# A change to a kernel

A Trainium2 kernel in raw Bass. Each change is traced through the code before it is run; then its result is given, and at the end why.

## The inputs

From the reference program:

~~~python
D_MODEL = 1024
BATCH = 1
SEQ = 256
DEPTH = 2
HEAD_DIM = 64
ROPE_THETA = 10000.0
EPS = 1e-6
Q_BLOCK = 128
A_HEADS = 4
IDX_HEADS = 8
IDX_DIM = 32
TOPK_MAX = 256
B_HEADS = 4
B_NOPE = 64
B_ROPE = 32
B_V = 64
B_Q_RANK = 256
B_KV_RANK = 128
C_HEADS = 8
C_KV_HEADS = 2
WINDOW = 128
D_FF = 2816
N_EXPERTS = 8
TOP_K = 2
EXPERT_FF = 3584
MOE_BLOCK = 256
N_DENSE = (DEPTH + 1) // 2
N_MOE = DEPTH // 2
IN_SIZES = (A_HEADS * HEAD_DIM, HEAD_DIM, HEAD_DIM,
            IDX_HEADS * IDX_DIM, IDX_DIM, IDX_HEADS,
            B_Q_RANK, B_KV_RANK, B_ROPE,
            C_HEADS * HEAD_DIM, C_KV_HEADS * HEAD_DIM, C_KV_HEADS * HEAD_DIM,
            3 * D_MODEL)
D_IN = sum(IN_SIZES)
kernel_name = 'hybrid_dsa_mla_swa_gated_moe'
~~~

The reference program's inputs, by name, type and shape:

~~~text
x: float32 [1, 256, 1024]
positions: int32 [1, 256]
attn_norm_g: float32 [2, 1024]
w_in: float32 [2, 1024, 4936]
a_q_norm_g: float32 [2, 64]
a_k_norm_g: float32 [2, 64]
b_cq_norm_g: float32 [2, 256]
b_ckv_norm_g: float32 [2, 128]
b_w_uq: float32 [2, 256, 384]
b_w_ukv: float32 [2, 128, 512]
b_qn_g: float32 [2, 64]
b_qr_g: float32 [2, 32]
b_kn_g: float32 [2, 64]
b_kr_g: float32 [2, 32]
c_q_norm_g: float32 [2, 64]
c_k_norm_g: float32 [2, 64]
c_sinks: float32 [2, 8]
w_a_out: float32 [2, 256, 1024]
w_b_out: float32 [2, 256, 1024]
w_c_out: float32 [2, 512, 1024]
w_o: float32 [2, 1024, 1024]
ffn_norm_g: float32 [2, 1024]
ffn_w1: float32 [1, 1024, 2816]
ffn_w3: float32 [1, 1024, 2816]
ffn_w2: float32 [1, 2816, 1024]
router_w: float32 [1, 1024, 8]
moe_w1: float32 [1, 8, 1024, 3584]
moe_w3: float32 [1, 8, 1024, 3584]
moe_w2: float32 [1, 8, 3584, 1024]
~~~

## The kernel

This version passes the check below. Parts that the changes do not touch are left out, as marked.

~~~python
from contextlib import ExitStack
import numpy as np
import concourse.bass as bass
from concourse import mybir
F32 = mybir.dt.float32
F32R = mybir.dt.float32r
I32 = mybir.dt.int32
U32 = mybir.dt.uint32
ALU = mybir.AluOpType
ACT = mybir.ActivationFunctionType
AX_X = mybir.AxisListType.X
P = 128
D_MODEL, SEQ, DEPTH = 1024, 256, 2
T = SEQ // P
# ... lines 15 to 17 left out
A_HEADS, B_HEADS, C_HEADS, C_KV = 4, 4, 8, 2
# ... lines 19 to 22 left out
COL, ATT = {}, 0
for _name, _size in SIZES.items():
    COL[_name] = ATT
    ATT += _size
W = 512
ATT_GROUPS = [(g * W, min(W, ATT - g * W)) for g in range(-(-ATT // W))]
GATE_GROUPS = 3 * D_MODEL // W
GATE_ORDER = [4, 5, 2, 3, 0, 1]
# ... lines 31 to 34 left out
E_RAW, E_PARTS = 7, 3
E_GROUPS = E_FF // W
# ... lines 37 to 44 left out
class BankRing:
    def __init__(self, taken_by):
        self.taken_by, self.order, self.index, self.highs = taken_by, [], {}, {}
    def add(self, name, reader):
        self.index[name] = len(self.order)
        if reader == "both":
            self.highs[name] = len(self.highs) + 1
            reader = "dve"
        self.order.append(reader)
    def no(self, name):
        return self.index[name] + 1
    def bank(self, name):
        return self.index[name] % 4
# ... lines 58 to 62 left out
    def taken(self, name):
        return self.count(self.index[name])
# ... lines 65 to 67 left out
def plan_units(w):
    units = []
# ... lines 70 to 96 left out
def hybrid_layers(nc, w, out, stop=None):
    with ExitStack() as ctx:
        def sb(name, shape, dt=F32):
# ... lines 100 to 106 stand in the diff
        tables_ready = sem("tables_ready")
        mla_loaded = sem("mla_loaded")
        raw_loaded = [sem(f"raw_loaded{i}") for i in range(RAW)]
        e_raw_loaded = [sem(f"expert_raw_loaded{i}") for i in range(E_RAW)]
        high_split, e_high_split = sem("high_split_by_pool"), sem("expert_high_split_by_act")
        low_split = dict(pool=sem("low_split_by_pool"), dve=sem("low_split_by_dve"))
        unit_used = sem("unit_used")
        acc_ready, aux_ready = sem("acc_ready"), sem("aux_ready")
        acc_taken = dict(act=sem("acc_taken_by_act"), dve=sem("acc_taken_by_dve"))
        aux_taken = dict(act=sem("aux_taken_by_act"), dve=sem("aux_taken_by_dve"))
        high_taken = sem("high_taken_by_act")
        gates_ready = sem("gates_ready")
        pool_step = sem("pool_step")
        masks_ready = sem("masks_ready")
        dve_step = sem("dve_step")
        angles_ready = sem("angles_ready")
        trig_ready = sem("trig_ready")
        normed = sem("normed")
        lowrank_ready = sem("lowrank_ready")
        roped_a = sem("roped_a")
        roped_c = sem("roped_c")
        mla_heads_ready = sem("mla_heads_ready")
        relu_used = sem("relu_used")
        logits_ready = sem("logits_ready")
        probs_ready = sem("probs_ready")
# ... lines 132 to 137 stand in the diff
        acc_bank = [ctx.enter_context(nc.psum_tensor(f"acc{i}", [P, W], F32)) for i in range(4)]
        aux_bank = [ctx.enter_context(nc.psum_tensor(f"aux{i}", [P, W], F32)) for i in range(4)]
        x_sb = sb("x_sb", [P, T, D_MODEL])
        xn = sb("xn", [P, T, D_MODEL])
# ... lines 142 to 144 left out
        iota8, iota_slot = sb("iota8", [P, 8]), sb("iota_slot", [P, P])
# ... lines 146 to 150 left out
        def lay(name, shape, dt=F32):
            return phases.enter_context(nc.sbuf_tensor(name, shape, dt))
# ... lines 153 to 166 left out
        def mix(name, shape, dt=F32):
            return scratch.enter_context(nc.sbuf_tensor(name, shape, dt))
        proj = mix("proj", [P, T, ATT])
        gates = mix("gates", [P, T, 3 * D_MODEL])
        swing = mix("swing", [P, 1280])
        logit = mix("logit", [P, 2, 4, SEQ])
# ... lines 173 to 179 stand in the diff
        kc2, ka2, ik4 = mix("kc2", [P, T, C_KV, P]), mix("ka2", [P, T, P]), mix("ik4", [P, T, P])
        qb, kvb = mix("qb", [P, T, 384]), mix("kvb", [P, T, 512])
        kcat = mix("kcat", [P, T, B_HEADS, 96])
        selmask = mix("selmask", [P, T, SEQ])
        ang = mix("ang", [P, 4, T, 32])
        merged = proj[:, :, COL["iq"]:COL["iq"] + D_MODEL]
        score = proj[:, :, COL["cq"]:COL["cq"] + SEQ]
        start_of = gates[:, :, :].rearrange("p t n -> p (t n)")
        gain_rows = start_of[0:64, 0:P]
        trig = start_of[:, P:P + 2 * T * 32].rearrange("p (a t d) -> p a t d", a=2, t=T)
        freq, pos_f = start_of[:, 256:288], start_of[:, 288:290]
        pos_i = mix("pos_i", [P, T], I32)
# ... lines 192 to 199 left out
        ffTl = ffn.enter_context(nc.sbuf_tensor("ffTl", [P, FF_CHUNKS, SEQ], F32R))
# ... lines 201 to 208 left out
        ridxf = sb("ridxf", [P, T, 8])
        gate2, onehot = sb("gate2", [P, T, 2]), sb("onehot", [P, T, 2, 8])
        chosen, gated = sb("chosen", [P, T, 8]), sb("gated", [P, T, 9])
# ... lines 212 to 220 left out
        acc, aux = BankRing(acc_taken), BankRing(aux_taken)
# ... lines 222 to 245 left out
        for l in range(DEPTH):
            for i in range(4):
                aux.add(("h", l, i), "both")
            for n in ("ika", "iq", "qa", "cq", "ckv"):
                aux.add((n, l), "act")
# ... lines 251 to 261 stand in the diff
                        aux.add(("lg", l, s, i), "dve")
                if s == 6:
# ... lines 264 to 289 left out
        E_ACC = ["act", "dve"] * E_GROUPS + ["act", "act"]
        HT = [0, 5] + list(range(7, 7 + E_GROUPS - 2))
        CB, PG = [1, 2, 3, 4], 6
# ... lines 293 to 296 left out
        units = plan_units(w)
# ... lines 298 to 302 left out
        def parts(name):
            n, shape = unit_no[name], shape_of[name]
# ... lines 305 to 311 stand in the diff
        def arrived(name):
            return low_done(unit_no[name])
# ... lines 314 to 323 left out
        for j, (_, n) in enumerate(FF_GROUPS):
# ... lines 325 to 337 left out
        def e_released(u, it):
            if u in E_OWN:
                return unit_used, it * len(E_OWN) + (OWN0 + E_OWN.index(u) + 1)
            fill = u // 2 + 1 if u < 4 * E_GROUPS else len(E_ACC)
# ... lines 342 to 357 left out
            return ring0[1].taken_by[r], it * order.count(r) + (base + order[:i + 1].count(r))
        ACCR, AUXR = (ACC0, acc), (AUX0, aux)
# ... lines 360 to 371 stand in the diff
        NROWS = r
        for key, name in (("aq", "a_q_norm_g"), ("ak", "a_k_norm_g"), ("qn", "b_qn_g"), ("qr", "b_qr_g"), ("kn", "b_kn_g"),
                          ("kr", "b_kr_g"), ("cq", "c_q_norm_g"), ("ck", "c_k_norm_g"), ("sink", "c_sinks")):
            o, n = GAINS[key]
            small.append((gains[:, :, o:o + n], w[name].partition_broadcast(P)))
        small.append((pos_i[:, :], w["positions"].rearrange("b (t p) -> p (b t)", p=P)))
# ... lines 378 to 384 stand in the diff
        def heads_of(buf, c0, heads, d):
            return buf[:, :, c0:c0 + heads * d].rearrange("p t (h d) -> p t h d", d=d)
# ... lines 387 to 395 stand in the diff
                return act.activation(dst, b[:, :] if src is None else src(b), func, **kw).then_inc(aux_taken["act"], 1)
            take_aux(("gains",), gainT[:, 0:NROWS], lambda b: b[:, 0:NROWS])
            def take_high(name, cols):
                act.wait_ge(aux_ready, aux.no(name))
# ... lines 400 to 403 left out
            def take_transposed(kind, l, row, dst):
                for i in range(4):
                    act.wait_ge(aux_ready, aux.no((kind, l, i)))
                    b = aux_bank[aux.bank((kind, l, i))]
                    for c in range(2):
                        ins = act.activation(dst[:, 2 * i + c, :], b[:, c * SEQ:(c + 1) * SEQ], ACT.Copy,
                                             scale=gainT[:, row + 2 * i + c:row + 2 * i + c + 1])
                    ins.then_inc(high_taken if (kind, l, i) in aux.highs else aux_taken["act"], 1)
# ... lines 412 to 425 stand in the diff
                        act.activation(gates[:, t, g * W:(g + 1) * W], acc_bank[acc.bank(("g", l, g, t))][:, :],
                                       func).then_inc(acc_taken["act"], 1)
# ... lines 428 to 430 left out
                act.wait_ge(aux_ready, aux.no(("ika", l)))
                b = aux_bank[aux.bank(("ika", l))]
                for v in range(2):
                    act.activation(kaz[64 * v:64 * v + 64, v, :], b[64 * v:64 * v + 64, 0:SEQ], ACT.Copy)
# ... lines 435 to 441 stand in the diff
                for c in range(2):
                    ins = act.activation(cqT[:, c, :], b[:, c * SEQ:(c + 1) * SEQ], ACT.Copy, scale=gainT[:, r + c:r + c + 1])
                ins.then_inc(aux_taken["act"], 1)
                r = GROW["b_ckv_norm_g", l]
                take_aux(("ckv", l), ckvT[:, :], lambda b: b[:, 0:SEQ], scale=gainT[:, r:r + 1])
                for t in range(T):
# ... lines 448 to 465 stand in the diff
                    for v in range(2):
                        ins = act.activation(kcz[64 * v:64 * v + 64, kv, v, :],
                                             b[64 * v:64 * v + 64, kv * SEQ:(kv + 1) * SEQ], ACT.Copy)
# ... lines 469 to 478 stand in the diff
                for s in range(len(JOBS) + 2):
                    if s == 6:
                        act.wait_ge(acc_ready, acc.no(("g", l, LAST_GATE, T - 1)))
                        take_head_outputs(2)
                        take_head_outputs(3)
                    if s < len(JOBS):
# ... lines 485 to 489 left out
                        for h in range(4):
                            row = logit[:, s % 2, h, 0:nk]
# ... lines 492 to 496 left out
                    if s == len(JOBS) - 1:
                        act.wait_ge(*acc.taken(("g", l, LAST_GATE, T - 1)))
# ... lines 499 to 535 left out
            def take_gathered(i, ready):
                row = GROW["ffn_norm_g", 1]
# ... lines 538 to 592 left out
        def _(pool):
            steps = [0]
            def link(ins):
                steps[0] += 1
                ins.then_inc(pool_step, 1)
                pool.wait_ge(pool_step, steps[0])
# ... lines 599 to 634 left out
        def _(dve):
            steps, splits = [0], [0]
            def link(ins):
                steps[0] += 1
                ins.then_inc(dve_step, 1)
                dve.wait_ge(dve_step, steps[0])
# ... lines 641 to 648 left out
            def split_low(count):
                for n in own_units[splits[0]:splits[0] + count]:
                    k = units[n][2][0] * units[n][2][1]
                    dve.wait_ge(high_split, n + 1)
                    dve.tensor_tensor(part_l[:, n % PARTS, 0:k], raw[:, n % RAW, 0:k],
                                      part_h[:, n % PARTS, 0:k].bitcast(F32), ALU.subtract).then_inc(low_split["dve"], 1)
                splits[0] += count
            def name_of_next():
                return units[own_units[splits[0]]][0]
            def take_low(name, dst, high, rows=None):
# ... lines 659 to 661 left out
                if rows is None:
                    dve.tensor_tensor(dst, b[:, 0:dst.shape[1] * n].rearrange("p (c n) -> p c n", n=n), high.bitcast(F32),
                                      ALU.subtract).then_inc(aux_taken["dve"], 1)
# ... lines 665 to 668 left out
                ins.then_inc(aux_taken["dve"], 1)
            def take_low_four(kind, l, row=None):
# ... lines 671 to 700 stand in the diff
                for h in range(2):
                    dve.tensor_copy(cos64[:, :, 32 * h:32 * h + 32], cos)
                    dve.tensor_copy(cos32[:, :, 16 * h:16 * h + 16], cos[:, :, 0:32:2])
                    dve.tensor_scalar(sin64[:, :, 32 * h:32 * h + 32], sin, 2.0 * h - 1.0, None, ALU.mult)
# ... lines 705 to 712 stand in the diff
                link(dve.tensor_scalar(xstat[:, :], xstat[:, :], 1.0 / D_MODEL, EPS, ALU.mult, ALU.add))
                root(xrstd[:, :], xstat[:, :], newton[:, 0, :, 0])
                for t in range(T):
                    dve.tensor_scalar(xn[:, t, :], x_sb[:, t, :], xrstd[:, t:t + 1], None, ALU.mult).then_inc(normed, 1)
# ... lines 717 to 742 left out
            def add_to_x(l_fill, t, h):
                b = acc_bank[acc.bank(l_fill)]
                dve.wait_ge(acc_ready, acc.no(l_fill))
# ... lines 746 to 763 stand in the diff
                mean_square(stat[:, :, 0:5], v.rearrange("p t (h d) -> p t h d", d=64), 64)
                split_low(1)
# ... lines 766 to 776 left out
                dve.wait_ge(*acc.taken(("p", l, 1, 1)))
                link(dve.tensor_scalar(iws[:, :, :], proj[:, :, COL["iw"]:COL["iw"] + 8],
                                       float(IDX_HEADS ** -0.5 * IDX_DIM ** -0.5), None, ALU.mult))
                link(rotate(heads_of(proj, COL["ik"], 1, 32), 1, 32,
# ... lines 781 to 786 stand in the diff
                mean_square(stat[:, :, 6:7], v[:, :, 256:384].unsqueeze(2), 128)
                mean_square(stat[:, :, 7:8], v[:, :, 384:416].unsqueeze(2), 32)
                finish_means(5, 8)
                scale_heads(heads_of(proj, COL["cq"], 1, 256), 5, 1, 256)
                dve.tensor_tensor(heads_of(proj, COL["ckv"], 1, 128), heads_of(proj, COL["ckv"], 1, 128),
                                  rstd[:, :, 6:7].unsqueeze(3).to_broadcast([P, T, 1, 128]), ALU.mult).then_inc(lowrank_ready, 1)
# ... lines 793 to 796 left out
                dve.wait_ge(*acc.taken(("p", l, len(ATT_GROUPS) - 1, 1)))
# ... lines 798 to 800 left out
                qc, kc = heads_of(proj, COL["qc"], 8, 64), heads_of(proj, COL["kc"], 2, 64)
# ... lines 802 to 805 left out
                rotate(kc, 2, 64, [kc2[:, :, :, 64 * v:64 * v + 64] for v in range(2)]).then_inc(roped_c, 1)
                dve.wait_ge(*aux.taken(("ukv", l, 1)))
# ... lines 808 to 833 left out
                for t in range(T):
                    nk = P * (t + 1)
                    per = W // nk
                    for i in range(2 * (t + 1)):
# ... lines 838 to 850 left out
                        ins.then_inc(relu_used, 1)
                        dve.wait_ge(relu_used, 6 * l + n)
# ... lines 853 to 855 left out
                def merge(m):
                    gi = "abc".index(m)
                    for t in range(T):
                        for h in range(2):
                            name = ("m", l, m, t, h)
# ... lines 861 to 877 stand in the diff
                        link(dve.max(top8[:, :], score[:, t, 0:nk]))
                        link(dve.match_replace(score[:, t, 0:nk], top8[:, :], score[:, t, 0:nk], REMOVED))
# ... lines 880 to 884 left out
                for s in range(len(JOBS) + 2):
                    if s < len(JOBS):
# ... lines 887 to 890 left out
                        if s >= 2:
                            dve.wait_ge(aux_ready, aux.no(("pt", l, s - 2, JOBS[s - 2][1])))
                        for i in range(t + 1):
                            dve.wait_ge(aux_ready, aux.no(("lg", l, s, i)))
                            b = aux_bank[aux.bank(("lg", l, s, i))]
                            dve.scalar_tensor_tensor(out=logit[:, s % 2, i * per:(i + 1) * per, 0:nk],
                                                     in0=b[:, :].rearrange("p (h k) -> p h k", k=nk), scalar=SCALE[m],
                                                     in1=mask.unsqueeze(1).to_broadcast([P, per, nk]),
                                                     op0=ALU.mult, op1=ALU.add).then_inc(aux_taken["dve"], 1)
# ... lines 900 to 920 left out
                    if s >= 2:
# ... lines 922 to 927 left out
                        dve.wait_ge(aux_ready, aux.no(("pv", l, q)))
                        b = aux_bank[aux.bank(("pv", l, q))]
                        c0 = Y_COL[m]
                        dve.tensor_tensor(xn[:, t, c0:c0 + 256].rearrange("p (h d) -> p h d", d=64),
                                          b[:, 0:256].rearrange("p (h d) -> p h d", d=64),
                                          rden[:, q % 4, :].unsqueeze(2).to_broadcast([P, 4, 64]), ALU.mult)\
                           .then_inc(aux_taken["dve"], 1)
                    if s == 6:
                        split_low(2)
                    if s == 8:
                        split_low(1)
                take_output(0)
# ... lines 940 to 956 stand in the diff
                    def take_hidden_low(j):
# ... lines 958 to 961 left out
                    for j, (_, n) in enumerate(FF_GROUPS):
# ... lines 963 to 968 left out
                        for t in range(T):
                            dve.wait_ge(acc_ready, acc.no(("h3", j, t)))
                            dve.wait_ge(*acc.taken(("h1", j, t)))
                            dve.tensor_tensor(ff_hidden[:, t, 0:n], ff_silu[:, t, 0:n],
                                              acc_bank[acc.bank(("h3", j, t))][:, 0:n], ALU.mult).then_inc(acc_taken["dve"], 1)
                        split_low(1)
                    split_low(1)
                    take_hidden_low(len(FF_GROUPS) - 1)
# ... lines 977 to 985 stand in the diff
                link(dve.max_index(ridx[:, t, :], rtop[:, t, :], rl[:, t, :]))
# ... lines 987 to 1006 stand in the diff
                                          scalar=1.0, in1=chosen[:, :, :], op0=ALU.add, op1=ALU.mult))
# ... lines 1008 to 1016 left out
            def take_gathered_low(i, high):
                row = GROW["ffn_norm_g", 1]
# ... lines 1019 to 1025 left out
                ins.then_inc(aux_taken["dve"], 1)
            def add_result(t, h, fill, ready):
                dve.wait_ge(aux_ready, ready)
# ... lines 1029 to 1040 left out
            with dve.Fori(0, passes) as ps:
                with dve.Fori(0, N_EXP) as e:
# ... lines 1043 to 1052 left out
                    def add_tile(t):
                        for h in range(2):
                            fill = CB[2 * t + h]
# ... lines 1056 to 1088 left out
        def _(pe):
# ... lines 1090 to 1109 left out
            def four(name, blocks):
                b = begin(aux, name)
                for i, src in enumerate(blocks):
                    m = src.shape[1]
                    ins = pe.transpose(b[0:m, i * P:(i + 1) * P], src, ident[:, :])
                ins.then_inc(aux_ready, 1)
# ... lines 1116 to 1162 left out
            for l in range(DEPTH):
# ... lines 1164 to 1168 left out
                def gate(i):
                    project("g", l, GATE_ORDER[i // 2], i % 2)
# ... lines 1171 to 1174 left out
                for nm in ("iq", "qa"):
                    four((nm, l), [proj[:, t, COL[nm] + c * P:COL[nm] + (c + 1) * P] for c in range(2) for t in range(T)])
                pe.wait_ge(lowrank_ready, l + 1)
# ... lines 1178 to 1184 stand in the diff
                    b = begin(aux, ("uq", l, t))
                    for c in range(2):
                        ins = pe.matmul(b[:, 0:384], cqT[:, c, t * P:(t + 1) * P], uq[:, c, :], start=(c == 0), stop=(c == 1))
                    ins.then_inc(aux_ready, 1)
# ... lines 1189 to 1194 stand in the diff
                    per = W // nk
                    for i in range(2 * (t + 1)):
                        b = begin(aux, ("ix", l, t, i))
# ... lines 1198 to 1217 stand in the diff
                           [("w" + m, l, u) for u in range(chunks // 2)], hTh[:, c0:c0 + chunks, :],
                           hTl[:, c0:c0 + chunks, :], chunks, side, pairs("yt", l, c0, c0 + chunks))
                for s in range(len(JOBS) + 2):
                    if s < len(JOBS):
# ... lines 1222 to 1224 left out
                        for i in range(t + 1):
# ... lines 1226 to 1237 left out
                            ins.then_inc(aux_ready, 1)
# ... lines 1239 to 1279 left out
                if l == 0:
                    def hidden_transposes(j):
                        n = FF_GROUPS[j][1]
                        for t in range(T):
                            pe.wait_ge(*acc.taken(("h3", j, t)))
# ... lines 1285 to 1298 left out
            for t in range(T):
                b = begin(aux, ("router", t))
                for k in range(KC):
                    if t == 0 and k % 2 == 0:
# ... lines 1303 to 1309 stand in the diff
            pe.matmul(b[:, 8:16], lower[:, :], chosen[:, 1, :], start=False, stop=True)
            pe.matmul(b[:, 16:24], ones[:, :], chosen[:, 0, :], start=True, stop=False)
            pe.matmul(b[:, 16:24], ones[:, :], chosen[:, 1, :], start=False, stop=True).then_inc(aux_ready, 1)
            def gather(i, b):
# ... lines 1314 to 1318 left out
                ins.then_inc(aux_ready, 1)
# ... lines 1320 to 1322 left out
            for h in range(2):
                b = begin(acc, ("y0", h))
                pe.matmul(b[:, :], pickT[:, 0, :], xn[:, 0, h * W:(h + 1) * W], start=True, stop=True).then_inc(acc_ready, 1)
            pe.wait_ge(passes_ready, 1)
            pe.wait_ge(acc_taken["act"], acc.order.count("act") - 2)
            pe.wait_ge(acc_taken["dve"], acc.order.count("dve"))
            def combine(t, h, b):
                pe.matmul(b[:, :], pickT[:, t, :], ysb[:, h * W:(h + 1) * W], start=True, stop=True).then_inc(aux_ready, 1)
# ... lines 1331 to 1396 left out
            pe.wait_ge(acc_taken["act"], n_it * E_ACC.count("act") + acc.order.count("act"))
# ... lines 1398 to 1402 left out
        def _(sp):
# ... lines 1404 to 1410 stand in the diff
                if name == ("p", 0, 2, 0):
                    load_mla(0)
                if name == ("p", 1, 0, 0):
                    sp.wait_ge(aux_ready, aux.no(("ukv", 0, 1)))
                    load_mla(1)
                sp.dma_start(in_slot(raw, n % RAW, shape), src).then_inc(raw_loaded[n % RAW], 16)
            w1, w3 = (w[k][0].rearrange("e (c p) n -> e p c n", p=P) for k in ("moe_w1", "moe_w3"))
            w2 = w["moe_w2"][0].rearrange("e (c p) n -> e p c n", p=P)
            def expert_unit(u, e, it):
                sp.wait_ge(low_split["dve"], it * E_UNITS + (LOW0 + u + 1 - E_RAW))
                if u < 4 * E_GROUPS:
                    j, side, half = u // 4, u // 2 % 2, u % 2
                    src = (w1, w3)[side][bass.ds(e, 1), :, 4 * half:4 * half + 4, j * W:(j + 1) * W]
                    dst = in_slot(e_raw, u % E_RAW, (4, W))
                else:
                    c = 2 * (u - 4 * E_GROUPS)
                    src = w2[bass.ds(e, 1), :, c:c + 2, :]
                    dst = in_slot(e_raw, u % E_RAW, (2, D_MODEL))
                sp.dma_start(dst, src.rearrange("e p c n -> p (e c) n")).then_inc(e_raw_loaded[u % E_RAW], 16)
            sp.wait_ge(acc_ready, acc.no(("o", DEPTH - 1, 1, 1)))
# ... lines 1431 to 1470 left out
~~~

## The check

Each version is built for the chip and then run in the instruction-level simulator with its race detector on. The run must end, and the outputs must be finite and agree with the reference within bounds. A version can fail by a data race, a semaphore race, a deadlock, NaN or inf, wrong values, a read of memory that it has not written, or a refusal by the build. The simulator fills memory that was never written with NaN and refuses most reads of bytes that still belong to an earlier tile. The race detector takes semaphore waits and drains, with what follows from them, as order. Queue order serves between TensorE's matmuls and transposes, except in the row-tile case below; on another engine it does not order a compute instruction's write after an earlier compute instruction's read, whatever the distance. It also counts as data races, when nothing orders them, two engines on one PSUM bank and 32-partition quadrant, reads included; two matmuls from different row tiles of one tiling mode into one bank and quadrant; and two Pool instructions in which different Q7 cores both read or both write the same 16 partitions, the cores being counted from each operand's start partition. A wait on an engine's compute instruction covers its earlier compute instructions. Most reads of SBUF or PSUM bytes last written under another tensor's name are refused, padding included.

## Change 1, to the kernel above

~~~diff
--- before.py
+++ after.py
@@ -100,7 +100,7 @@
             return ctx.enter_context(nc.sbuf_tensor(name, shape, dt))
         def sem(name):
             return ctx.enter_context(nc.semaphore(name))
-        x_loaded = sem("x_loaded")
+        x_loaded = [sem(f"x_loaded{t}") for t in range(T)]
         rows_loaded = sem("gain_rows_loaded")
         consts_loaded = sem("consts_loaded")
         ident_ready = sem("ident_ready")
@@ -132,6 +132,7 @@
         merged_ready = sem("merged_ready")
         hidden_ready = sem("hidden_ready")
         routed = sem("routed")
+        chosen_ready = sem("chosen_ready")
         passes_ready = sem("passes_ready")
         onehot_ready = sem("onehot_ready")
         stored = sem("stored")
@@ -173,7 +174,8 @@
         probT = mix("probT", [P, 2, 8, P])
         sq = probT[:, :, :, :].rearrange("p a b c -> p (a b c)")
         qcT = mix("qcT", [P, 4, SEQ])
-        cqT, iqT = qcT[:, 0:2, :], qcT[:, 2:4, :]
+        cqT = qcT[:, 0:2, :]
+        iqT = proj[:, :, COL["iq"]:COL["iq"] + SEQ]
         qaT = mix("qaT", [P, 2, SEQ])
         qbT, kbT = mix("qbT", [P, B_HEADS, SEQ]), mix("kbT", [P, B_HEADS, SEQ])
         ckvT = mix("ckvT", [P, SEQ])
@@ -251,11 +253,11 @@
             for n in ("uq", "ukv"):
                 for t in range(T):
                     aux.add((n, l, t), "act")
+            for n in ("kc", "qc0", "qc1", "qb0", "qb1", "kb0", "kb1"):
+                aux.add((n, l), "act")
             for t in range(T):
                 for i in range(2 * (t + 1)):
                     aux.add(("ix", l, t, i), "act")
-            for n in ("kc", "qc0", "qc1", "qb0", "qb1", "kb0", "kb1"):
-                aux.add((n, l), "act")
             for s in range(len(JOBS) + 2):
                 if s < len(JOBS):
                     for i in range(JOBS[s][1] + 1):
@@ -305,7 +307,8 @@
             return in_slot(part_h, n % PARTS, shape), in_slot(part_l, n % PARTS, shape)
         def e_parts(u, shape):
             return in_slot(e_part_h, u % E_PARTS, shape), in_slot(e_part_l, u % E_PARTS, shape)
-        low_by = ["pool" if name[0] == "g" else "dve" for name, _, _ in units]
+        by_pool = lambda name: name[0] == "wo" and name[2] == 0 or name[0] == "g" and name[2:] != (GATE_ORDER[0], 0)
+        low_by = ["pool" if by_pool(name) else "dve" for name, _, _ in units]
         LOW0 = low_by.count("dve")
         def low_done(n):
             return low_split[low_by[n]], low_by[:n + 1].count(low_by[n])
@@ -360,12 +363,12 @@
         X_AFTER = 4
         def rows_of(name, l, n):
             return w[name][l].rearrange("(c p) -> c p", p=P), n // P
-        small = []
+        small, rows_in = [], []
         r = 0
         GROW = {}
         for name, n in (("attn_norm_g", D_MODEL), ("ffn_norm_g", D_MODEL), ("b_cq_norm_g", B_QR), ("b_ckv_norm_g", B_KVR)):
             k = DEPTH * n // P
-            small.append((gain_rows[r:r + k, :], w[name].rearrange("l (c p) -> (l c) p", p=P)))
+            rows_in.append((gain_rows[r:r + k, :], w[name].rearrange("l (c p) -> (l c) p", p=P)))
             for l in range(DEPTH):
                 GROW[name, l] = r + l * n // P
             r += k
@@ -378,7 +381,7 @@
         small.append((wr[:, :, :], w["router_w"][0].rearrange("(c p) e -> p c e", p=P)))
         x_view = w["x"].rearrange("b (t p) d -> p (b t) d", p=P)
         out_view = out.rearrange("b (t p) d -> p (b t) d", p=P)
-        ROWS, CONSTS = 16 * 4, 16 * (len(small) - 4)
+        ROWS, CONSTS = 16 * len(rows_in), 16 * len(small)
         def gain(key, l, heads):
             o, n = GAINS[key]
             return gains[:, l:l + 1, o:o + n].unsqueeze(1).to_broadcast([P, T, heads, n])
@@ -387,9 +390,8 @@
         block = ctx.enter_context(nc.Block())
         @block.scalar
         def _(act):
-            for i, (dst, src) in enumerate(small):
-                act.dma_start(dst, src, allow_slow_non_contiguous=(dst.dtype == I32))\
-                   .then_inc(rows_loaded if i < 4 else consts_loaded, 16)
+            for dst, src in small:
+                act.dma_start(dst, src, allow_slow_non_contiguous=(dst.dtype == I32)).then_inc(consts_loaded, 16)
             def take_aux(name, dst, src=None, func=ACT.Copy, **kw):
                 act.wait_ge(aux_ready, aux.no(name))
                 b = aux_bank[aux.bank(name)]
@@ -412,14 +414,14 @@
             for l in range(DEPTH):
                 act.wait_ge(*aux.taken(("gains",)))
                 take_transposed("h", l, GROW["attn_norm_g", l], hTh)
-                if l == 0:
-                    act.wait_ge(angles_ready, 1)
-                    act.activation(trig[:, :, :, :], ang[:, 2:4, :, :], ACT.Sin).then_inc(trig_ready, 1)
                 for g, (c0, n) in enumerate(ATT_GROUPS):
                     for t in range(T):
                         act.wait_ge(acc_ready, acc.no(("p", l, g, t)))
                         act.activation(proj[:, t, c0:c0 + n], acc_bank[acc.bank(("p", l, g, t))][:, 0:n], ACT.Copy)\
                            .then_inc(acc_taken["act"], 1)
+                    if (l, g) == (0, 0):
+                        act.wait_ge(angles_ready, 2)
+                        act.activation(trig[:, :, :, :], ang[:, 2:4, :, :], ACT.Sin).then_inc(trig_ready, 1)
                 def take_gates(g, func):
                     for t in range(T):
                         act.wait_ge(acc_ready, acc.no(("g", l, g, t)))
@@ -435,7 +437,7 @@
                 for v in range(4):
                     ins = act.activation(ikz[32 * v:32 * v + 32, v, :], b[32 * v:32 * v + 32, SEQ:2 * SEQ], ACT.Copy)
                 ins.then_inc(aux_taken["act"], 1)
-                take_aux(("iq", l), iqT[:, :, :].rearrange("p a b -> p (a b)"))
+                take_aux(("iq", l), iqT, lambda b: b[:, :].rearrange("p (a b) -> p a b", a=2))
                 take_aux(("qa", l), qaT[:, :, :].rearrange("p a b -> p (a b)"))
                 act.wait_ge(aux_ready, aux.no(("cq", l)))
                 b, r = aux_bank[aux.bank(("cq", l))], GROW["b_cq_norm_g", l]
@@ -448,18 +450,6 @@
                     take_aux(("uq", l, t), qb[:, t, :], lambda b: b[:, 0:384])
                 for t in range(T):
                     take_aux(("ukv", l, t), kvb[:, t, :])
-                n = 0
-                act.wait_ge(roped_c, l + 1)
-                for t in range(T):
-                    for i in range(2 * (t + 1)):
-                        k = 6 * l + n
-                        if n >= 2:
-                            act.wait_ge(relu_used, k - 1)
-                        act.wait_ge(aux_ready, aux.no(("ix", l, t, i)))
-                        act.activation(swing[:, (n % 2) * W:(n % 2 + 1) * W], aux_bank[aux.bank(("ix", l, t, i))][:, :],
-                                       ACT.Relu).then_inc(aux_taken["act"], 1)
-                        n += 1
-                take_gates(GATE_ORDER[1], ACT.Sigmoid)
                 act.wait_ge(aux_ready, aux.no(("kc", l)))
                 b = aux_bank[aux.bank(("kc", l))]
                 for kv in range(C_KV):
@@ -469,10 +459,22 @@
                 ins.then_inc(aux_taken["act"], 1)
                 for i in range(2):
                     take_aux((f"qc{i}", l), qcT[:, 2 * i:2 * i + 2, :].rearrange("p a b -> p (a b)"))
+                take_gates(GATE_ORDER[1], ACT.Sigmoid)
                 for nm, dst in (("qb", qbT), ("kb", kbT)):
                     for i in range(2):
                         take_aux((f"{nm}{i}", l), dst[0:96, 2 * i:2 * i + 2, :].rearrange("p a b -> p (a b)"),
                                  lambda b: b[0:96, :])
+                n = 0
+                act.wait_ge(roped_c, l + 1)
+                for t in range(T):
+                    for i in range(2 * (t + 1)):
+                        k = 6 * l + n
+                        if n >= 2:
+                            act.wait_ge(relu_used, k - 1)
+                        act.wait_ge(aux_ready, aux.no(("ix", l, t, i)))
+                        act.activation(swing[:, (n % 2) * W:(n % 2 + 1) * W], aux_bank[aux.bank(("ix", l, t, i))][:, :],
+                                       ACT.Relu).then_inc(aux_taken["act"], 1)
+                        n += 1
                 take_gates(GATE_ORDER[2], ACT.Sigmoid)
                 def take_head_outputs(i):
                     take_high(("yt", l, i), hTh[:, 2 * i:2 * i + 2, :])
@@ -671,30 +673,28 @@
                 for i in range(4):
                     rows = None if row is None else gainT[:, row + 2 * i:row + 2 * i + 2]
                     take_low((kind, l, i), hTl[:, 2 * i:2 * i + 2, :], hTh[:, 2 * i:2 * i + 2, :], rows)
-            def find_angles():
-                dve.wait_ge(consts_loaded, CONSTS)
-                dve.wait_ge(masks_ready, 1)
+            def find_angles(row, turn, shift):
+                if row == 2:
+                    dve.wait_ge(consts_loaded, CONSTS)
+                    dve.wait_ge(masks_ready, 1)
                 TWO_PI, MAGIC = 2.0 * np.pi, 1.5 * 2.0 ** 23
                 C1 = 6.28125
                 C2 = float(np.round((TWO_PI - C1) * 2 ** 19) / 2 ** 19)
                 C3 = float(TWO_PI - C1 - C2)
-                link(dve.tensor_copy(pos_f[:, :], pos_i[:, :]))
-                link(dve.tensor_tensor(ang[:, 0, :, :], freq[:, :].unsqueeze(1).to_broadcast([P, T, 32]),
-                                       pos_f[:, :].unsqueeze(2).to_broadcast([P, T, 32]), ALU.mult))
-                for row, turn, shift in ((2, 0.0, 0.0), (3, 0.25, np.pi / 2)):
-                    r = ang[:, row, :, :]
-                    k = ang[:, 1, :, :]
-                    link(dve.tensor_scalar(k, ang[:, 0, :, :], float(1.0 / TWO_PI), turn, ALU.mult, ALU.add))
-                    link(dve.tensor_scalar(k, k, MAGIC, None, ALU.add))
-                    link(dve.tensor_scalar(k, k, -MAGIC, None, ALU.add))
-                    link(dve.scalar_tensor_tensor(out=r, in0=k, scalar=-C1, in1=ang[:, 0, :, :], op0=ALU.mult, op1=ALU.add))
-                    link(dve.scalar_tensor_tensor(out=r, in0=k, scalar=-C2, in1=r, op0=ALU.mult, op1=ALU.add))
-                    link(dve.scalar_tensor_tensor(out=r, in0=k, scalar=-C3, in1=r, op0=ALU.mult, op1=ALU.add))
-                    link(dve.tensor_scalar(r, r, float(shift), 3.1415925, ALU.add, ALU.min))
-                    ins = dve.tensor_scalar(r, r, -3.1415925, None, ALU.max)
-                    if row == 2:
-                        link(ins)
-                ins.then_inc(angles_ready, 1)
+                if row == 2:
+                    link(dve.tensor_copy(pos_f[:, :], pos_i[:, :]))
+                    link(dve.tensor_tensor(ang[:, 0, :, :], freq[:, :].unsqueeze(1).to_broadcast([P, T, 32]),
+                                           pos_f[:, :].unsqueeze(2).to_broadcast([P, T, 32]), ALU.mult))
+                r, k = ang[:, row, :, :], ang[:, 1, :, :]
+                link(dve.tensor_scalar(k, ang[:, 0, :, :], float(1.0 / TWO_PI), turn, ALU.mult, ALU.add))
+                link(dve.tensor_scalar(k, k, MAGIC, None, ALU.add))
+                link(dve.tensor_scalar(k, k, -MAGIC, None, ALU.add))
+                link(dve.scalar_tensor_tensor(out=r, in0=k, scalar=-C1, in1=ang[:, 0, :, :], op0=ALU.mult, op1=ALU.add))
+                link(dve.scalar_tensor_tensor(out=r, in0=k, scalar=-C2, in1=r, op0=ALU.mult, op1=ALU.add))
+                link(dve.scalar_tensor_tensor(out=r, in0=k, scalar=-C3, in1=r, op0=ALU.mult, op1=ALU.add))
+                link(dve.tensor_scalar(r, r, float(shift), 3.1415925, ALU.add, ALU.min))
+                dve.tensor_scalar(r, r, -3.1415925, None, ALU.max).then_inc(angles_ready, 1)
+                dve.wait_ge(angles_ready, row - 1)
             def spread_tables():
                 dve.wait_ge(trig_ready, 1)
                 sin, cos = trig[:, 0, :, :], trig[:, 1, :, :]
@@ -705,8 +705,14 @@
                     ins = dve.tensor_scalar(sin32[:, :, 16 * h:16 * h + 16], sin[:, :, 0:32:2], 2.0 * h - 1.0, None, ALU.mult)
                 link(ins)
                 dve.memset(top8[:, :], 0.0).then_inc(tables_ready, 1)
-            def norm_x():
-                for t in range(T):
+            def norm_x(fill=None):
+                for t in range(T):
+                    if fill is None:
+                        dve.wait_ge(x_loaded[t], 16)
+                    else:
+                        for h in range(2):
+                            add_to_x(fill(t, h), t, h)
+                        dve.wait_ge(*acc.taken(fill(t, 1)))
                     ins = dve.scalar_tensor_tensor(out=swing[:, 0:D_MODEL], in0=x_sb[:, t, :], scalar=1.0, in1=x_sb[:, t, :],
                                                    op0=ALU.mult, op1=ALU.mult, accum_out=xstat[:, t:t + 1])
                     link(ins)
@@ -746,18 +752,17 @@
                 xs = x_sb[:, t, h * W:(h + 1) * W]
                 dve.tensor_tensor(xs, xs, b[:, :], ALU.add).then_inc(acc_taken["dve"], 1)
             for l in range(DEPTH):
-                if l:
-                    dve.wait_ge(*acc.taken(("y", 1, 1)))
-                else:
-                    dve.wait_ge(x_loaded, 16)
-                norm_x()
+                norm_x((lambda t, h: ("y", t, h)) if l else None)
                 if l == 0:
                     split_low(1)
                 dve.wait_ge(*aux.taken(("gains",)))
                 take_low_four("h", l, GROW["attn_norm_g", l])
-                split_low(3)
+                split_low(2)
                 if l == 0:
-                    find_angles()
+                    find_angles(2, 0.0, 0.0)
+                split_low(1)
+                if l == 0:
+                    find_angles(3, 0.25, np.pi / 2)
                 qa, ka = heads_of(proj, COL["qa"], 4, 64), heads_of(proj, COL["ka"], 1, 64)
                 dve.wait_ge(*acc.taken(("p", l, 0, 1)))
                 v = squares(0, 320, 900)
@@ -781,6 +786,7 @@
                             [ik4[:, :, 32 * v:32 * v + 32].unsqueeze(2) for v in range(4)]))
                 rotate(heads_of(proj, COL["iq"], 8, 32), 8, 32, [heads_of(proj, COL["iq"], 8, 32)]).then_inc(roped_a, 1)
                 dve.wait_ge(roped_a, l + 1)
+                split_low(1)
                 dve.wait_ge(*acc.taken(("p", l, 2, 1)))
                 v = squares(COL["cq"], 416, 0)
                 mean_square(stat[:, :, 5:6], v[:, :, 0:256].unsqueeze(2), 256)
@@ -861,17 +867,16 @@
                             dve.wait_ge(acc_ready, acc.no(name))
                             b = acc_bank[acc.bank(name)]
                             e = gates[:, t, gi * D_MODEL + h * W:gi * D_MODEL + (h + 1) * W]
-                            dst = merged[:, t, h * W:(h + 1) * W]
-                            o = dst if m == "c" else swing[:, 0:W]
-                            dve.tensor_tensor(o, b[:, :], e, ALU.mult).then_inc(acc_taken["dve"], 1)
-                            if m != "c":
-                                dve.wait_ge(*acc.taken(name))
-                                ins = dve.tensor_tensor(dst, dst, swing[:, 0:W], ALU.add)
-                                if m == "a" and h == 1:
-                                    ins.then_inc(merged_ready, 1)
-                                    dve.wait_ge(merged_ready, 2 * l + t + 1)
-                                else:
-                                    link(ins)
+                            to = merged[:, t, :] if m == "c" else swing[:, 0:D_MODEL]
+                            dve.tensor_tensor(to[:, h * W:(h + 1) * W], b[:, :], e, ALU.mult).then_inc(acc_taken["dve"], 1)
+                        dve.wait_ge(*acc.taken(name))
+                        if m != "c":
+                            ins = dve.tensor_tensor(merged[:, t, :], merged[:, t, :], swing[:, 0:D_MODEL], ALU.add)
+                            if m == "a":
+                                ins.then_inc(merged_ready, 1)
+                                dve.wait_ge(merged_ready, 2 * l + t + 1)
+                            else:
+                                link(ins)
                 def best_of(t, rounds):
                     nk = P * (t + 1)
                     for r in rounds:
@@ -940,17 +945,12 @@
                 dve.wait_ge(*acc.taken(("g", l, 2, 1)))
                 dve.wait_ge(gates_ready, l + 1)
                 merge("b")
-                split_low(1)
                 merge("a")
                 take_low_four("mt", l)
                 split_low(3)
                 if l == 0:
                     split_low(1)
-                for t in range(T):
-                    for h in range(2):
-                        add_to_x(("o", l, t, h), t, h)
-                dve.wait_ge(*acc.taken(("o", l, 1, 1)))
-                norm_x()
+                norm_x(lambda t, h, l=l: ("o", l, t, h))
                 if l == 0:
                     take_low_four("f", l, GROW["ffn_norm_g", l])
                     split_low(1)
@@ -977,9 +977,6 @@
                     while name_of_next()[0] == "w2":
                         split_low(1)
                     split_low(1)
-                    for t in range(T):
-                        for h in range(2):
-                            add_to_x(("y", t, h), t, h)
             for t in range(T):
                 dve.wait_ge(*aux.taken(("router", t)))
                 link(dve.max(rtop[:, t, :], rl[:, t, :]))
@@ -987,20 +984,21 @@
             link(dve.tensor_copy(ridxf[:, :, :], ridx[:, :, :]))
             dve.tensor_tensor(gate2[:, :, 0:1], rtop[:, :, 1:2], rtop[:, :, 0:1], ALU.subtract).then_inc(routed, 1)
             for k in range(2):
-                dve.tensor_tensor(onehot[:, :, k, :], iota8[:, :].unsqueeze(1).to_broadcast([P, T, 8]),
-                                  ridxf[:, :, k:k + 1].to_broadcast([P, T, 8]), ALU.is_equal)
+                ins = dve.tensor_tensor(onehot[:, :, k, :], iota8[:, :].unsqueeze(1).to_broadcast([P, T, 8]),
+                                        ridxf[:, :, k:k + 1].to_broadcast([P, T, 8]), ALU.is_equal)
+            link(ins)
+            dve.tensor_tensor(chosen[:, :, :], onehot[:, :, 0, :], onehot[:, :, 1, :], ALU.add).then_inc(chosen_ready, 1)
             dve.wait_ge(routed, 2)
             link(dve.tensor_scalar(gate2[:, :, 0:1], gate2[:, :, 1:2], 1.0, None, ALU.add))
             link(dve.reciprocal(gate2[:, :, 0:1], gate2[:, :, 0:1]))
             link(dve.tensor_tensor(gate2[:, :, 1:2], gate2[:, :, 1:2], gate2[:, :, 0:1], ALU.mult))
             link(dve.tensor_tensor(gated[:, :, 0:8], onehot[:, :, 0, :], gate2[:, :, 0:1].to_broadcast([P, T, 8]), ALU.mult))
-            link(dve.tensor_tensor(chosen[:, :, :], onehot[:, :, 1, :], gate2[:, :, 1:2].to_broadcast([P, T, 8]), ALU.mult))
-            link(dve.tensor_tensor(gated[:, :, 0:8], gated[:, :, 0:8], chosen[:, :, :], ALU.add))
-            dve.tensor_tensor(chosen[:, :, :], onehot[:, :, 0, :], onehot[:, :, 1, :], ALU.add).then_inc(routed, 1)
+            link(dve.tensor_tensor(onehot[:, :, 1, :], onehot[:, :, 1, :], gate2[:, :, 1:2].to_broadcast([P, T, 8]), ALU.mult))
+            link(dve.tensor_tensor(gated[:, :, 0:8], gated[:, :, 0:8], onehot[:, :, 1, :], ALU.add))
             link(dve.tensor_copy(gated[:, :, 8:9], gated[:, :, 0:1]))
             dve.memset(pickT[:, :, :], 0.0)
             link(dve.memset(slot_flat[:, :, 2 * N_EXP:], -1.0))
-            dve.wait_ge(routed, 3)
+            dve.wait_ge(chosen_ready, 1)
             dve.wait_ge(aux_ready, aux.no(("slots",)))
             b = aux_bank[aux.bank(("slots",))]
             link(dve.scalar_tensor_tensor(out=slot_of[:, :, 0, :], in0=b[:, 0:16].rearrange("p (t e) -> p t e", t=T),
@@ -1178,7 +1176,6 @@
                 cq, ckv = proj[:, :, COL["cq"]:COL["ckv"]], proj[:, :, COL["ckv"]:COL["kr"]]
                 four(("cq", l), [cq[:, t, c * P:(c + 1) * P] for c in range(2) for t in range(T)])
                 four(("ckv", l), [ckv[:, t, :] for t in range(T)])
-                gate(2)
                 pe.wait_ge(mla_loaded, 32 * (l + 1))
                 pe.wait_ge(*aux.taken(("ckv", l)))
                 for t in range(T):
@@ -1189,6 +1186,19 @@
                 for t in range(T):
                     b = begin(aux, ("ukv", l, t))
                     pe.matmul(b[:, :], ckvT[:, t * P:(t + 1) * P], ukv[:, :], start=True, stop=True).then_inc(aux_ready, 1)
+                gate(2)
+                pe.wait_ge(roped_c, l + 1)
+                four(("kc", l), [kc2[:, t, kv, :] for kv in range(C_KV) for t in range(T)])
+                for i in range(2):
+                    four((f"qc{i}", l), [proj[:, t, COL["qc"] + c * P:COL["qc"] + (c + 1) * P]
+                                         for c in (2 * i, 2 * i + 1) for t in range(T)])
+                gate(3)
+                gate(4)
+                pe.wait_ge(mla_heads_ready, l + 1)
+                for i in range(2):
+                    four((f"qb{i}", l), [qb[:, t, 96 * h:96 * h + 96] for h in (2 * i, 2 * i + 1) for t in range(T)])
+                for i in range(2):
+                    four((f"kb{i}", l), [kcat[:, t, h, :] for h in (2 * i, 2 * i + 1) for t in range(T)])
                 pe.wait_ge(*aux.taken(("iq", l)))
                 for t in range(T):
                     nk = P * (t + 1)
@@ -1198,20 +1208,7 @@
                         h0 = i * per
                         pe.matmul(b[:, :].rearrange("p (h k) -> p h k", k=nk), iqT[:, h0 // 4, t * P:(t + 1) * P],
                                   ikz[:, h0 % 4:h0 % 4 + per, 0:nk], start=True, stop=True).then_inc(aux_ready, 1)
-                gate(3)
-                pe.wait_ge(roped_c, l + 1)
-                four(("kc", l), [kc2[:, t, kv, :] for kv in range(C_KV) for t in range(T)])
-                for i in range(2):
-                    four((f"qc{i}", l), [proj[:, t, COL["qc"] + c * P:COL["qc"] + (c + 1) * P]
-                                         for c in (2 * i, 2 * i + 1) for t in range(T)])
-                pe.wait_ge(mla_heads_ready, l + 1)
-                for i in range(2):
-                    four((f"qb{i}", l), [qb[:, t, 96 * h:96 * h + 96] for h in (2 * i, 2 * i + 1) for t in range(T)])
-                for i in range(2):
-                    four((f"kb{i}", l), [kcat[:, t, h, :] for h in (2 * i, 2 * i + 1) for t in range(T)])
-                gate(4)
                 gate(5)
-                pe.wait_ge(*aux.taken(("kb1", l)))
                 side = lambda h: slice(h * W, (h + 1) * W)
                 def mix_out(m, c0, chunks):
                     stream({(t, h): ("m", l, m, t, h) for t in range(T) for h in range(2)},
@@ -1303,7 +1300,7 @@
                         pe.wait_ge(*aux.taken(("f", DEPTH - 1, k // 2)))
                     ins = pe.matmul(b[:, 0:N_EXP], h2T[:, k, t * P:(t + 1) * P], wr[:, k, :], start=(k == 0), stop=(k == KC - 1))
                 ins.then_inc(aux_ready, 1)
-            pe.wait_ge(routed, 3)
+            pe.wait_ge(chosen_ready, 1)
             b = begin(aux, ("slots",))
             pe.matmul(b[:, 0:8], lower[:, :], chosen[:, 0, :], start=True, stop=True)
             pe.matmul(b[:, 8:16], ones[:, :], chosen[:, 0, :], start=True, stop=False)
@@ -1404,7 +1401,10 @@
             def load_mla(l):
                 sp.dma_start(uq[:, :, :], w["b_w_uq"][l].rearrange("(c p) n -> p c n", p=P)).then_inc(mla_loaded, 16)
                 sp.dma_start(ukv[:, :], w["b_w_ukv"][l]).then_inc(mla_loaded, 16)
-            sp.dma_start(x_sb[:, :, :], x_view).then_inc(x_loaded, 16)
+            for dst, src in rows_in:
+                sp.dma_start(dst, src).then_inc(rows_loaded, 16)
+            for t in range(T):
+                sp.dma_start(x_sb[:, t, :], x_view[:, t, :]).then_inc(x_loaded[t], 16)
             for n, (name, src, shape) in enumerate(units):
                 if n >= RAW:
                     sp.wait_ge(*low_done(n - RAW))
~~~

### Trace

**Step 1. Hunks.**
- `x_loaded` becomes two semaphores. `chosen_ready` is added.
- `iqT` moves from `qcT[:, 2:4, :]` to the iq columns of `proj`.
- `aux.add`: kc, qc, qb and kb now precede the six `ix` fills.
- `by_pool`: Pool gets the low split of wo units with `name[2] == 0`. DVE gets gate unit (GATE_ORDER[0], 0).
- Gain-row DMAs move from ACT to SP. x is loaded per t.
- ACT: Sin follows the group 0 take, the `ix` takes follow kb, and the second gate take follows qc.
- `find_angles` is split into two calls. `norm_x` absorbs the adds. `merge` works on 1024 columns.
- `split_low(1)` is added after roped_a and removed between merges b and a. One MoE part uses `onehot` in place.
- PE: new order, the wait on kb1 is gone, and slots wait on `chosen_ready`. SP: new loads.

**Step 2. Loads.** `rows_in` has 4 entries, so `ROWS` = 64, as before. `small` no longer holds them, so `CONSTS` = 16·len(small) equals the old 16·(len−4). Each wait takes the full total, so no partial count can meet it. `x_loaded[t]` receives one 16 and `norm_x` waits for 16 on the same t. The Trainium skill's DMA page warns that two DMAs in flight on one semaphore can satisfy a partial wait. Separate semaphores avoid that.

**Step 3. iqT over proj.** PE transposes `proj[:, t, COL["iq"]+c*P...]` into the bank with blocks in order c, then t: offset c·256 + t·128. ACT writes `b.rearrange("p (a b) -> p a b", a=2)` to [P, 2, 256], so a = c. The matmul reads `iqT[:, h0 // 4, t*P:(t+1)*P]`: for t=0, i=1, h0=4 it reads half 1, columns 0:128. The mapping is right. Does ACT overwrite the source too early? `act.wait_ge(aux_ready, aux.no(("iq", l)))` comes after all four transposes. Its bytes are read under the name `proj`, which is also the name written. fp32 SBUF is a legal matmul operand.

**Step 4. Who else writes those columns before ix reads them?** DVE's iq rotate ends at `roped_a`, before the transposes. `score` starts at cq, another column group. `merged` starts exactly at iq, and `merge("c")` is its first writer. It waits on acc_ready of ("m", l, "c", ...), a PE fill issued by `mix_out`, after all ix matmuls. MATMULs complete in program order, so that wait covers the reads. Layer 1's `proj` writes lie later still.

**Step 5. qcT.** `cqT` stays in `qcT[:, 0:2]`, and qc0's take overwrites it. ACT waits for aux_ready of qc0, which PE issues after both uq fills. `qcT[:, 2:4]` has no iqT reader any more.

**Step 6. Ring order.** The list gives uq, uq, ukv, ukv, kc, qc0, qc1, qb0, qb1, kb0, kb1, ix×6. PE issues exactly that. ACT takes exactly that, with gates between. All are "act" entries, so counts and issue order agree.

**Step 7. Removed `pe.wait_ge(*aux.taken(("kb1", l)))`.** Can a lg matmul read `kbT` or `qbT` too early? There are four banks, so the fill k places on reuses bank k mod 4. ix fill 0 follows qb0, fill 1 qb1, fill 2 kb0, fill 3 kb1. Beginning fill 3 needs kb1 taken, and there are six ix fills before the first lg. The body of `begin` is left out, but bank reuse requires that wait, so kb1's take is ordered.

**Step 8. Progress between engines.** PE: ukv, gate(2), wait roped_c, kc, qc, gate(3), gate(4), wait mla_heads_ready, qb, kb, ix, gate(5). ACT: ukv, kc, qc, gates[1], qb, kb, ix, gates[2]. DVE: rotate kc gives roped_c, waits for ukv, makes the heads, then the ix loop. gates[1] needs gate(3), which precedes qb on PE. gate(4) needs banks whose earlier occupants are gates[0] and p, which ACT takes earlier. ACT's ix n=2 waits `relu_used` ≥ 6l+1, which DVE gives after consuming n=0. No cycle appears. `swing` stays behind roped_c as before.

**Step 9. Low splits.** Per layer DVE gains one gate unit and one `split_low(1)`, and loses one wo unit and one `split_low(1)`. Is exactly one wo unit lost? `plan_units` is left out. The mix units are `("w" + m, l, u)` with two chunks each, so wo's eight chunks would give u = 0..3. The old count is 1 + 3 and the new one is 3, which fits one Pool unit. `e_released` and SP use computed counts. `LOW0` = count of "dve", and each layer's total is unchanged: +1 −1.

Could the added split stall? It stands after roped_a, which feeds ika, and before lowrank_ready. It waits on `high_split` of an own unit no later than the first gate unit, whose slot depends on earlier units PE can already use. The lines placing gate(0) are left out.

**Step 10. Angles.** Call row 2 increments to 1 and waits ≥1. Call row 3 increments to 2 and waits ≥2. ACT waits 2. The `k` row rewritten by the second call is covered by the first wait. ACT now needs p group 0, whose two units are in the first three DVE splits, so find_angles(3) is reached. `trig` and `freq` lie at columns 128:288 of gates group 0, and group 0 comes fifth in GATE_ORDER.

**Step 11. norm_x.** For t=0: adds h=0,1, waits taken(fill(0,1)), squares into swing, link. For t=1 the same. The in-place x writes are covered by the wait on the later add. Swing's second write follows the first link. The y adds moved to layer 1's start follow the same splits as before.

**Step 12. merge.** For b, t=0: two products into swing 0:512 and 512:1024, `wait_ge(*acc.taken(name))` with name at h=1 covers both, then one add and `link`. At t=1 swing is rewritten after that link. For a, `merged_ready` reaches 2l+1, then 2l+2. merge c waits before b reads.

**Step 13. Routing.** `link(ins)` covers both onehot writes, then chosen is written. Onehot slice 1 is overwritten after several links; each later link covers the chosen read. PE waits `chosen_ready` ≥ 1. `routed` now stops at 2: DVE's 1 and an unseen second. Lines 1008-1016, which might read onehot, are left out; the printed slot computation uses `chosen`.

**Step 14. Forecast.** No fault is reached in printed lines. The riskiest new access is ix reading `iqT` inside `proj`, closed by `pe.wait_ge(*aux.taken(("iq", l)))` before it and by merge c's acc_ready wait after it. The remaining risk is the wo unit count and unseen routing readers. A pass is expected.

Verdict before the run: it passes the check (chance of passing: 80 in 100).

### Result

The version failed with a data race.

~~~text
RaceCondition: Single-core race (core 0)
WRITE(swing) without proper synchronization with prior op READ(ffTl) which is PE instruction #1792, but this WRITE is only synchronized with PE instructions through #1783.
Prior Instruction I-5252 :  PE Matmult out=[dt.float32@acc3_set:[[512, 128], [1, 512]]] in=[dt.float32r@part_h_set+512:[[4096, 128], [1, 512]], dt.float32r@ffTl_set+5248:[[5632, 128], [1, 128]]] start_tensor_calc=False stop_tensor_calc=False tile_size=(128, 128) tile_position=(0, 0) 
Current Instruction I-2138 : DVE TensorScalarPtr wait:S[acc_taken_by_dve]>=30 out=[dt.float32@swing_set:[[1280, 128], [1, 1024]], dt.float32@xstat_set:[[2, 128], [1, 1]]] in=[dt.float32@x_sb_set:[[2048, 128], [1, 1024]], 1, dt.float32@x_sb_set:[[2048, 128], [1, 1024]]] op0=AluOpType.mult reverse0=False op1=AluOpType.mult reverse1=False apply_transpose=False is_tensor_scalar_addr=False is_scalar_tensor_tensor=True is_tensor_tensor_scan=False negate_second_output=False  update:S[dve_step]++1
~~~

## Trying a fix

The message says DVE's 1024-column write of `swing`, with `accum_out` in `xstat`, is ordered after PE only through #1783, while PE #1792 reads `ffTl`. The two tensors likely share bytes, the mixer and feed-forward scratch being laid in turn. Offset 5248 is 20·256 + 128: chunk 20, t = 1, so the matmul belongs to a ("y", 1, h) fill on acc3. The old layer 1 waited for `acc.taken(("y", 1, 1))` before `norm_x()`. With `norm_x((lambda t, h: ("y", t, h)) if l else None)` the squares of t = 0 follow only `taken(fill(0, 1))`. A repair can order the first `swing` write after the last y matmul. One `acc_ready` wait inside `norm_x` supplies that and keeps the early adds. The o fills keep their split, since `swing` belongs to the mixer phase they close.

~~~diff
--- before.py
+++ after.py
@@ -714,4 +714,6 @@
                             add_to_x(fill(t, h), t, h)
                         dve.wait_ge(*acc.taken(fill(t, 1)))
+                        if fill(t, 1)[0] == "y":
+                            dve.wait_ge(acc_ready, acc.no(fill(T - 1, 1)))
                     ins = dve.scalar_tensor_tensor(out=swing[:, 0:D_MODEL], in0=x_sb[:, t, :], scalar=1.0, in1=x_sb[:, t, :],
                                                    op0=ALU.mult, op1=ALU.mult, accum_out=xstat[:, t:t + 1])
~~~

The wait counts the completion of ("y", 1, 1), the last y fill, so every read of `ffTl` precedes the squares. The four y fills have four banks, and all w2 splits stand before `norm_x`, so PE can finish without a further take by DVE and no deadlock appears. No count changes. The risk is a second fault hidden so far, in the routing lines, the wo unit count or the o-phase overlap. Chance of passing: 77 in 100.

The patched version passed the check.

The run confirms that waiting for ("y", 1, 1) before the first layer 1 square removes the race and brings no deadlock; the patched version was not run on a chip. The patch cures the fault. It gives up the overlap of the t=0 square with the t=1 y matmuls, while the o fills keep theirs. That ("y", 1, 1) is the last y fill rests on left-out `acc.add` lines, as does the place of its bank.

## Why change 1 failed

Rule: a write needs a wait that covers every earlier read of the same bytes on another engine, whatever tensor name the reader used. It comes from the message and from the Trainium skill's overview: engines are ordered only by semaphores. Before the change, the `acc_ready` wait on the last y fill in `add_to_x`, placed ahead of both squares, protected these lines. A chip is exposed too: DVE may overwrite `ffTl` before the read. Whether it loses that race was not run.

The trace in hindsight. Step 11 failed. It said "squares into swing, link" and "Swing's second write follows the first link", which orders DVE against itself only. It assumed `swing` had no other owner, and for the y case it checked only that the splits came in the same order.

The printed code gave a warning, though not the overlap itself, since the lines that set up the stacks are left out. `mix` allocates `swing` from `scratch`, while `ffTl` comes from `ffn`, a separate stack. The change moves the t=1 adds, and the wait on the last y fill with them, behind the t=0 square. Step 11 never listed what else that wait protected.

Step 14 carried the error on in "No fault is reached in printed lines" and its forecast of a pass. It also named `iqT` as the riskiest access, which was the wrong place: the runs reported nothing there, and the patched version keeps it.

To carry over. When a wait for the last fill of a phase is split into per-tile waits, list every buffer written after the early wait and ask whether its bytes belong, under any name, to a buffer that another engine still reads for the later tile.
